# A change to a kernel

A Trainium2 kernel in Tile. Each change is traced through the code before it is run; then its result is given, and at the end why.

## The inputs

From the reference program:

~~~python
D_MODEL = 1024
BATCH = 1
SEQ = 1024
DEPTH = 1
CHUNK = 64
Q_BLOCK = 128
EPS = 1e-6
ATTN_HEADS = 16
HEAD_DIM = 64
Q_RANK = 256
KV_RANK = 128
IDX_HEADS = 16
IDX_DIM = 64
TOPK_MAX = 256
NUM_BUCKETS = 32
MAX_DISTANCE = 128
D_INNER = 2 * D_MODEL
SSD_HEADDIM = 64
SSD_HEADS = D_INNER // SSD_HEADDIM
SSD_GROUPS = 8
D_STATE = 128
CONV_W = 4
CONV_DIM = D_INNER + 2 * SSD_GROUPS * D_STATE
D_FF = -(-8 * D_MODEL // (3 * 256)) * 256
IN_SIZES = [Q_RANK, KV_RANK, IDX_DIM, IDX_HEADS, D_INNER, CONV_DIM, SSD_HEADS, D_MODEL, D_MODEL]
IN_COLS = int(sum(IN_SIZES))
IN_SPLITS = [int(v) for v in np.cumsum(IN_SIZES)[:-1]]
kernel_name = "hybrid_dsa_ssd_gated_block"
~~~

The reference program's inputs, by name, type and shape:

~~~text
x: float32 [1, 1024, 1024]
c: float32 [1, 1024]
positions: int32 [1, 1024]
ada_w: float32 [1024, 6144]
ada_b: float32 [6144]
pre_norm_mix: float32 [1024]
post_norm_mix: float32 [1024]
pre_norm_ffn: float32 [1024]
post_norm_ffn: float32 [1024]
w_in: float32 [1024, 8688]
q_norm: float32 [256]
kv_norm: float32 [128]
w_uq: float32 [256, 2048]
w_uv: float32 [16, 128, 64]
rel_bias: float32 [32, 16]
w_qidx: float32 [256, 1024]
kidx_norm: float32 [64]
conv_w: float32 [4, 4096]
conv_b: float32 [4096]
dt_bias: float32 [32]
a_log: float32 [32]
d_skip: float32 [32]
ssd_norm: float32 [2048]
w_o_attn: float32 [1024, 1024]
w_o_ssd: float32 [2048, 1024]
w_out: float32 [1024, 1024]
w_ffn_in: float32 [1024, 5632]
w_ffn_out: float32 [2816, 1024]
~~~

## The kernel

This version passes the check below. Parts that the changes do not touch are left out, as marked.

~~~python
import math
from contextlib import ExitStack, contextmanager
from itertools import zip_longest
import numpy as np
import concourse.bass as bass
import concourse.tile as tile
from concourse import mybir
F32 = mybir.dt.float32
F32R = mybir.dt.float32r
BF = mybir.dt.bfloat16
AF = mybir.ActivationFunctionType
OP = mybir.AluOpType
AX = mybir.AxisListType
P = 128
D = 1024
L = 1024
KT = D // P
NT = L // P
EPS = 1e-6
Q_RANK, KV_RANK, HEADS, HD = 256, 128, 16, 64
TOPK = 256
D_INNER, SSD_HEADS, GROUPS = 2048, 32, 8
D_FF = 2816
FT = D_FF // P
NEG = -1e30
BIGGEST = float(np.finfo(np.float32).max)
LOWEST = -BIGGEST
QC = 256
# ... lines 29 to 35 stand in the diff
POA_BOTH = 5
AT_IN_Q = 4
WARM = 8
Y_IN_Q = range(8, 12)
SK = 8
COLS = {}
_n = 0
for _name, _w in (("ada_b", 48), ("pre_mix", 8), ("post_mix", 8), ("pre_ffn", 8), ("post_ffn", 8),
                  ("q_norm", 2), ("kv_norm", 1), ("kidx_norm", 1), ("conv_b", 32), ("cw0", 32),
                  ("cw1", 32), ("cw2", 32), ("cw3", 32), ("ssd_norm", 16), ("c", 8)):
    COLS[_name] = (_n, _w)
    _n += _w
NVEC = _n
TC = dict(schedule_with_timeline_sim=True)
class Arena:
    def __init__(self, ctx, tc, tag, slots, cols):
        self.pool = ctx.enter_context(tc.tile_pool(name="arena" + tag, bufs=slots))
        self.slots, self.tag, self.cols = slots, tag, cols
    def __call__(self, name, shape=None, dt=F32):
        return self.pool.tile(list(shape or (P, self.cols)), dt, name=name, tag=self.tag, bufs=self.slots)
def build(tc, a, dbg=None, stop=99, slots=None):
    nc = tc.nc
    V, S, G, T, SP = nc.vector, nc.scalar, nc.gpsimd, nc.tensor, nc.sync
    ctx = ExitStack()
    n_slots = dict(H=32, Q=26, R=8, EV=9, raw=4, hi=3, lo=3)
    n_slots.update(slots or {})
    con = ctx.enter_context(tc.tile_pool(name="con", bufs=1))
    sm = ctx.enter_context(tc.tile_pool(name="sm", bufs=2))
    wp = ctx.enter_context(tc.tile_pool(name="wp", bufs=2))
    vp = ctx.enter_context(tc.tile_pool(name="vp", bufs=1))
    H_ = Arena(ctx, tc, "H", n_slots["H"], 512)
    Q = Arena(ctx, tc, "Q", n_slots["Q"], 512)
    R = Arena(ctx, tc, "R", n_slots["R"], 1024)
    EV = Arena(ctx, tc, "EV", n_slots["EV"], 512)
    pd = ctx.enter_context(tc.tile_pool(name="pd", bufs=3, space=bass.MemoryType.PSUM))
# ... lines 71 to 73 left out
        return pd.tile([P, 512], F32, name=name, tag="d", bufs=3)
    def bank(name):
        return ps.tile([P, 512], F32, name=name, tag="s", bufs=5)
    def f(x):
        return x.bitcast(F32)
    def half(b):
        return slice(512 * b, 512 * b + 512)
    BS = (0, 1)
    ALL = slice(0, 512)
    P3 = ((0, 0), (0, 1), (1, 0))
    def dump(key, ap, idx=None):
        if dbg is not None and key in dbg:
# ... lines 86 to 89 left out
    def in_order(*engines, behind=False):
# ... lines 91 to 94 left out
        n = next(k for k in reversed(range(len(traced))) if traced[k] is last) + 1
# ... lines 96 to 110 left out
    class Stream:
# ... lines 112 to 115 left out
        def plan(self, items):
            self.q.extend(items)
        def tile(self, part, dt):
            return wp.tile([P, self.width, P], dt, name=self.tag + "raw hi lo".split()[part],
                           tag=self.tag + str(part), bufs=self.bufs[part])
        def load(self):
# ... lines 122 to 124 left out
            self.hi = behind(S.activation(hi[:, :kt], raw[:, :kt], AF.Copy))
            self.lo = behind(self.eng[len(self.tiles) % len(self.eng)].tensor_tensor(lo[:, :kt], raw[:, :kt], f(hi[:, :kt]), op=OP.subtract))
            self.tiles.append((hi, lo))
        def next(self):
            self.used += 1
            while len(self.tiles) < min(self.used - 1 + self.ahead, len(self.q)):
                self.load()
            return self.tiles[self.used - 1]
    W = Stream("w", 4, n_slots["raw"], n_slots["hi"], n_slots["lo"], n_slots["hi"] - 1)
    def small_weights(src):
        raw, hi, lo = (wp.tile([P, 4, P], dt, name=tag, tag=tag, bufs=1)
                       for tag, dt in (("uraw", F32), ("uh", F32R), ("ul", F32R)))
        behind(SP.dma_start(raw, src))
        behind(S.activation(hi, raw, AF.Copy))
# ... lines 139 to 145 left out
    def col(name, j=0, n=1):
        o, _ = COLS[name]
# ... lines 148 to 180 left out
    def dense(outs, pcs, xs):
        for pi, ((hi, lo), k0, ks) in enumerate(pcs):
            for o, b, sl in outs:
                for i, k in enumerate(ks):
                    for wt, xi in ((hi, 0), (hi, 1), (lo, 0)):
                        T.matmul(o, wt[:, k0 + i, :], xs[k][xi][b][:, sl],
                                 start=pi == 0 and i == 0 and wt is hi and xi == 0,
                                 stop=pi == len(pcs) - 1 and i == len(ks) - 1 and wt is lo)
# ... lines 189 to 197 left out
    def wpieces(ks, n=4):
        return [(W.next(), 0, ks[i:i + n]) for i in range(0, len(ks), n)]
    def split_to(src, hi, lo, lo_eng=None):
        S.activation(hi, src, AF.Copy)
        (lo_eng or V).tensor_tensor(lo, src, f(hi), op=OP.subtract)
# ... lines 203 to 207 left out
    def rstd(sqs, n, rows=P, nt=4):
        p8 = bank("p8")
        for i, sq in enumerate(sqs):
            for t in range(nt):
                T.matmul(p8[:, t:t + 1], sq[:rows, t * P:(t + 1) * P], ones[:rows, 0:1], start=t == 0 and i == 0,
# ... lines 213 to 218 left out
    def rspread(r, nt=4):
        pt = bank("prn")
# ... lines 221 to 223 left out
    def rbank(sq, n, rows=P, nt=4):
        return rspread(rstd([sq], n, rows, nt), nt)
    X0 = [[Q(f"x{k}"), None] for k in range(KT)]
    for k in range(KT):
        (S if k in (1, 3, 5) else SP).dma_start(X0[k][0], a["xT"][k][:, half(0)])
# ... lines 229 to 235 left out
    def ada_mm(k, ts):
# ... lines 237 to 242 left out
        S.activation(acc, p[:, 0:256], AF.Copy)
# ... lines 244 to 251 left out
        return con.tile([P, 1024], F32, name="steady", tag="steady")
# ... lines 253 to 257 left out
    def ada_slow(j):
        at = col("ada_b", j)
        for h in range(2):
            t = wp.tile([P, 4, P], F32, name="adaw", tag="adaw", bufs=2).rearrange("p k m -> p (k m)")
            tc.add_manual_dep(SP.dma_start(t, a["ada_t"][j - 16][:, 512 * h:512 * h + 512]).ins, rows[1], mybir.DependencyInfo(
                mybir.DependencyClass.NoSync, mybir.DependencyReason.DATA), reason="behind")
            to = mod[:, j:j + 1] if h else sm.tile([P, 1], F32, name="adas", bufs=4)
            last = next(i for i in reversed(nc.cur_bb.bb.instructions) if i.engine == mybir.EngineType.DVE)
            tc.add_manual_dep(V.tensor_tensor_reduce(t, t, rows[0][:, 512 * h:512 * h + 512], op0=OP.mult, op1=OP.add,
                                                     scale=1.0, scalar=at, accum_out=to).ins, last.name, mybir.DependencyInfo(
# ... lines 268 to 271 left out
    rx, Hs, first = [None, None], [([None, None], [None, None]) for _ in range(KT)], {}
# ... lines 273 to 280 left out
    def x_squares(b, ks, sums):
        for k in ks:
            sq = Q("sq")
            S.activation(sq, X0[k][b], AF.Square)
            if k > 1:
                V.tensor_tensor(sq, sq, sums[k % 2], op=OP.add)
            sums[k % 2] = sq
    def k_load(k, gate=None, after=None):
        raw = EV("p1raw", (P, 3, P))
        ts = [R(f"ada{k}", (P, 4, 256)) for _ in range(2)]
        if gate is not None:
            for t in (raw[:, 0], ts[0][:, 0], ts[1][:, 0]):
                S.activation(t[:, 0:1], gate[:, 0:1], AF.Copy)
# ... lines 294 to 334 left out
    with in_order(*ORDERED):
# ... lines 336 to 338 left out
        sums = [None, None], [None, None]
        x_squares(0, range(2), sums[0])
# ... lines 341 to 345 left out
        x_squares(0, range(2, 8), sums[0])
# ... lines 347 to 349 left out
        r0 = rstd(sums[0], D)
# ... lines 351 to 355 left out
        S.activation(rx[0], pr0, AF.Copy)
        pp1 = [[(bank if t or b else bank_d)(f"pp{t}") for b in BS] for t in range(3)]
# ... lines 358 to 366 left out
        x_squares(1, range(4), sums[1])
# ... lines 368 to 370 left out
        x_squares(1, range(4, 8), sums[1])
# ... lines 372 to 375 left out
        r1 = rstd(sums[1], D)
# ... lines 377 to 381 left out
        S.activation(rx[1], pr1, AF.Copy)
# ... lines 383 to 417 left out
    pmi = [bank_d("pmi"), bank("pmi")]
    dense([(pmi[b], b, ALL) for b in BS], wpieces(ks8), Hs)
    QN = [([None, None], [None, None]) for _ in range(2)]
    KS = ([None, None], [None, None])
    lat = [[Q("lat") for b in BS] for t in range(4)]
    for t, pp in ((0, pp1[0]), (1, pp1[1]), (2, pp1[2]), (3, pmi)):
        for b in BS:
            if b:
                V.tensor_copy(lat[t][b], pp[b])
            else:
                S.activation(lat[t][b], pp[b], AF.Copy)
    misc = lat[3]
    for b in BS:
        raw, sacc = [lat[t][b] for t in range(2)], None
        for t in range(2):
            sq = Q("sq")
            S.activation(sq, raw[t], AF.Square)
            if t:
                V.tensor_tensor(sq, sq, sacc, op=OP.add)
            sacc = sq
        pr = rbank(sacc, Q_RANK)
        for t in range(2):
            V.scalar_tensor_tensor(raw[t], raw[t], col("q_norm", t), pr, op0=OP.mult, op1=OP.mult)
            QN[t][0][b], QN[t][1][b] = split(Q, raw[t], "qn", lo_eng=G)
            dump("qn", raw[t], (t, slice(None), half(b)))
    for b in BS:
        m, sq = misc[b], Q("sq")
        S.activation(sq[0:64], m[0:64], AF.Square)
        pr = rbank(sq, 64, rows=64)
        kn = Q("kn")
        V.scalar_tensor_tensor(kn[0:64], m[0:64], col("kidx_norm")[0:64], pr[0:64], op0=OP.mult, op1=OP.mult)
        hi, lo = Q("ksh", dt=F32R), Q("ksl", dt=F32R)
        for o in (0, 64):
            S.activation(hi[o:o + 64], kn[0:64], AF.Copy)
            V.tensor_tensor(lo[o:o + 64], kn[0:64], f(hi[0:64]), op=OP.subtract)
        KS[0][b], KS[1][b] = hi, lo
        dump("kn", kn[0:64], (slice(None), half(b)))
    def consts(kept):
        return (kept[:, 0:256].rearrange("p (t h) -> p t h", t=NT), kept[:, 256:512].rearrange("p (t h) -> p t h", t=NT),
                kept[:, 512:768].rearrange("p (t h) -> p t h", t=NT), kept[:, 768:896].rearrange("p (c h) -> p c h", c=NCH))
    kept = steady()
    dt, acum, decay, cdec = consts(kept)
    widx = kept[:, 896:1024].rearrange("p (t h) -> p t h", t=NT)
    tmp = [wp.tile([P, 4, P], F32, name="dt_tmp", tag="adaw", bufs=2).rearrange("p (i t) (u h) -> p i (t u) h", i=2, h=32)
           for _ in range(2)]
    xd, e, q, pl = (x[:, i] for x in tmp for i in range(2))
    dA = q
    for b in BS:
        pt = bank("pmt")
        for t in range(4):
            T.transpose(pt[:, t * P:(t + 1) * P], misc[b][:, t * P:(t + 1) * P], ident)
        pt3 = pt.rearrange("p (t c) -> p t c", t=4)
        V.tensor_scalar(widx[:, 4 * b:4 * b + 4], pt3[:, :, 96:112], 1.0 / 32.0, None, op0=OP.mult)
        V.tensor_tensor(xd[:, 4 * b:4 * b + 4], pt3[:, :, 64:96], dtb[:, None, :].to_broadcast([P, 4, 32]), op=OP.add)
    def dt_part():
        S.activation(e, xd, AF.Abs)
        i = S.activation(e, e, AF.Exp, scale=-1.0).ins.name
        nA = con.tile([P, 32], F32, name="nA")
        tc.add_manual_dep(S.activation(nA, alb, AF.Exp).ins, i, mybir.DependencyInfo(
            mybir.DependencyClass.NoSync, mybir.DependencyReason.DATA), reason="behind")
        V.tensor_scalar(q, e, 2.0, None, op0=OP.add)
        V.reciprocal(q, q)
        V.tensor_tensor(q, e, q, op=OP.mult)
        V.tensor_tensor(e, q, q, op=OP.mult)
        V.tensor_scalar(pl, e, 1.0 / 17.0, None, op0=OP.mult)
        for m in (15, 13, 11, 9, 7, 5, 3):
            V.scalar_tensor_tensor(pl, pl, 1.0 / m, e, op0=OP.add, op1=OP.mult)
        V.scalar_tensor_tensor(pl, pl, 1.0, q, op0=OP.add, op1=OP.mult)
        V.tensor_scalar(pl, pl, 2.0, None, op0=OP.mult)
        V.scalar_tensor_tensor(dt, xd, 0.0, pl, op0=OP.max, op1=OP.add)
        V.scalar_tensor_tensor(dA, dt, -1.0, nA[:, None, :].to_broadcast([P, NT, 32]), op0=OP.mult, op1=OP.mult)
        pc = bank("pcum")
        pcv = pc[:, 0:256].rearrange("p (c t h) -> p c t h", c=NCH, t=2)
        dAv = dA.rearrange("p (c t) h -> p c t h", t=2)
        T.matmul(pc[:, 0:256], tri, dA.rearrange("p t h -> p (t h)"), start=True, stop=False)
        T.matmul(pcv[:, :, 1, :], ones, dAv[:, :, 0, :], start=False, stop=True)
        ptot = bank("ptot")
        T.matmul(ptot[:, 0:128], ones, dAv[:, :, 0, :], start=True, stop=False)
        T.matmul(ptot[:, 0:128], ones, dAv[:, :, 1, :], start=False, stop=True)
        V.tensor_copy(acum.rearrange("p t h -> p (t h)"), pc[:, 0:256])
        tot = e[:, 0:NCH, :]
        V.tensor_copy(tot.rearrange("p c h -> p (c h)"), ptot[:, 0:128])
        V.tensor_tensor(decay.rearrange("p (c t) h -> p c t h", t=2), tot[:, :, None, :].to_broadcast([P, NCH, 2, 32]),
                        acum.rearrange("p (c t) h -> p c t h", t=2), op=OP.subtract)
        S.activation(decay, decay, AF.Exp)
        S.activation(cdec, tot, AF.Exp)
        for b in BS:
            pa = bank("pacT")
            for t in range(4):
                T.transpose(pa[0:32, t * P:(t + 1) * P], acum[:, 4 * b + t, :], ident)
            for dst, fn in ((d_ac, AF.Copy), (d_ea, AF.Exp)):
# ... lines 509 to 519 left out
    V.tensor_tensor(rbias, rbias, rlast, op=OP.subtract)
    pb = bank("ptbl")
    T.matmul(pb[0:16, 0:384], rbias, onehot, start=True, stop=True)
    S.activation(tbl, pb[0:16, 0:384], AF.Copy)
# ... lines 524 to 529 left out
    acc = {i: (Q if i < 4 else R)(f"acc{i}") for i in range(QT0, NT)}
    for c in range(8):
        if c % 2 == 0:
            wq = small_weights(a["w_qidx"][c // 2])
        pq = [bank("pqi") for b in BS]
        dense([(pq[0][:, 256:512], 0, slice(256, 512)), (pq[1], 1, ALL)], [(wq, 2 * (c % 2), [0, 1])], QN)
        qss = []
        for hh in range(2):
            o, oo = 64 * hh, 64 - 64 * hh
            qs = []
            for b in BS:
                t = Q("qs", dt=F32R)
                cl = slice(256, 512) if b == 0 else ALL
                pv = pq[b][o:o + 64, cl]
                S.activation(t[o:o + 64, cl], pv, AF.Copy)
                V.tensor_tensor(t[oo:oo + 64, cl], pv, f(t[o:o + 64, cl]), op=OP.subtract)
                qs.append(t)
            qss.append(qs)
        for hh in range(2):
            qs = qss[hh]
            hd = 2 * c + hh
            for i in range(QT0, NT):
                n = (i + 1) * P
                st = qs[i // 4][:, (i % 4) * P:(i % 4 + 1) * P]
                rel = R("rel")
                for b in range(-(-n // 512)):
                    w_ = min(512, n - 512 * b)
                    pr = bank("prel")
                    for x in range(2):
                        T.matmul(pr[:, 0:max(w_, 256)], st, KS[x][b][:, 0:max(w_, 256)], start=x == 0, stop=x == 1)
# ... lines 560 to 565 left out
    uvraw = [Q("uvraw") for _ in range(2)]
# ... lines 567 to 569 left out
    for b in BS:
# ... lines 571 to 575 left out
        dump("kv", kv, (slice(None), half(b)))
    for x in range(2):
        uvp = split(Q, uvraw[x], "uv")
        for j in range(NT):
            pv = bank("pv")
# ... lines 581 to 583 left out
            S.activation(t, pv, AF.Copy)
            SP.dma_start(d_v[4 * x:4 * x + 4, :, j, :].rearrange("a p n -> p a n"), t.rearrange("p (a n) -> p a n", a=4))
    TINY = 2.0 ** -126
    class Ranked:
        def __init__(self, tiles, eng):
            self.tiles, self.eng = tiles, eng
            self.n = [(i + 1) * P for i in tiles]
            for name in ("c", "ce", "cand", "cnt", "kk", "ks", "sg", "tm"):
                setattr(self, name, sm.tile([P, len(tiles)], F32, name=name + "_", tag=name + eng, bufs=1))
            self.junk = Q("junk", (P, 1024), BF)
            self.small = V
        def rows(self):
            return [(x, acc[i][:, 0:self.n[x]]) for x, i in enumerate(self.tiles)]
        def count(self, op, at, eng):
            for x, y in self.rows():
# ... lines 599 to 602 left out
                else:
                    S.activation(jk, y, AF.Sign, scale=-1.0, bias=a_, accum_out=o)
# ... lines 605 to 613 left out
        def start(self):
            for (x, y), i in zip(self.rows(), self.tiles):
                V.memset(y[0:64, self.n[x] - 64:self.n[x]], LOWEST)
                dump("iscore", y, (i, slice(None), slice(0, self.n[x])))
# ... lines 618 to 620 left out
            for x, y in self.rows():
# ... lines 622 to 649 left out
        def mark(self):
            for x, y in self.rows():
# ... lines 652 to 654 left out
            for x, d in self.rows():
# ... lines 656 to 664 left out
    for i in range(QT0, NT):
# ... lines 666 to 670 left out
    for _ in zip_longest(*(g.bits() for g in groups)):
        pass
    for g in groups:
        g.mark()
    if dbg is not None and "mk" in dbg:
        for i in MK:
            n = (i + 1) * P
            t = R("t")
            V.tensor_copy(t[:, 0:n], MK[i])
            dump("mk", t[:, 0:n], (i, slice(None), slice(0, n)))
    if stop <= 2:
        ctx.close()
        return
    qscale = KV_RANK ** -0.5
    def biases(hp, u):
        if u == U_ORDER[0]:
            att["nb"] = load_bias(hp)
        out = []
        for i in (2 * u, 2 * u + 1):
            n = (i + 1) * P
            nw = min(n, 256)
            nm = Q("nm", (P, 2, 256))
            mk = MK[i][:, n - nw:n] if i in MK else dmask[:, 256 - nw:256]
            j = G.tensor_tensor(nm[:, :, 0:nw], att["nb"][:, :, 256 - nw:256], mk[:, None, :].to_broadcast([P, 2, nw]), op=OP.add)
            if hp == 0 and u in U_ORDER[:2]:
                tc.add_manual_dep(j.ins, W.lo, mybir.DependencyInfo(
                    mybir.DependencyClass.NoSync, mybir.DependencyReason.DATA), reason="behind")
# ... lines 698 to 711 stand in the diff
        for t in range(2):
            i = 2 * u + t
            n = (i + 1) * P
            near = max(0, n - 256)
            nw = n - near
# ... lines 717 to 723 stand in the diff
                    if hh == 0:
                        pair = R("lg")
                    lg = pair[:, half(hh)]
                mx = sm.tile([P, 4], F32, name="mx", bufs=6)
                pb_ = {}
                for o_, w_ in ((a_, n - a_),) + (((0, a_),) if a_ else ()):
                    p = bank("plg")
                    w2 = max(w_, 256)
                    for x, (qi, ki) in enumerate(P3):
                        T.matmul(p[:, 0:w2], st[qi], KVT[ki][:, o_:o_ + w2], start=x == 0, stop=x == 2)
                    pb_[o_] = p
                parts = [(a_, near, n, nm[:, hh, 0:nw])]
                if near > a_:
                    parts.append((a_, a_, near, MK[i][:, a_:near]))
                if a_:
                    parts.append((0, 0, a_, MK[i][:, 0:a_]))
                m = 3e38
                for x, (o_, s_, e_, add) in enumerate(parts):
                    V.tensor_tensor_reduce(lg[:, s_:e_], pb_[o_][:, s_ - o_:e_ - o_], add, op0=OP.add, op1=OP.min,
                                           scale=-1.0, scalar=m, accum_out=mx[:, x:x + 1])
                    m = mx[:, x:x + 1]
                S.activation(lg[:, 0:n], lg[:, 0:n], AF.Exp, scale=-1.0, bias=m, accum_out=rr[:, 2 * t + hh:2 * t + hh + 1])
                out[hh, t] = lg
                yield
    def att_out(hp, u, vt, PR):
        V.reciprocal(PR["rr"], PR["rr"])
        r2 = sm.tile([P, 2, 2, 64], F32, name="r2", bufs=1)
        G.tensor_copy(r2, PR["rr"].rearrange("p (t h) -> p t h", t=2)[:, :, :, None].to_broadcast([P, 2, 2, 64]))
        po = bank("po")
# ... lines 753 to 755 left out
        def turn(j):
            ts = (0, 1) if j < last else (1,)
            sl = slice(ts[0], 2)
            pt = (bank if j % 2 else bank_d)("pt")
            ptv = pt.rearrange("p (h t n) -> p h t n", h=2, t=2)
            for hh in range(2):
                for t in ts:
                    T.transpose(ptv[:, hh, t, :], PR[hh, t][:, j * P:(j + 1) * P], ident)
# ... lines 764 to 766 left out
            else:
                S.activation(pc[:, :, sl], ptv[:, :, sl], AF.Copy)
# ... lines 769 to 774 left out
        for j in range(last + 1):
            pc, sl = parts.pop(j)
            for hh in range(2):
                T.matmul(pov[64 * hh:64 * hh + 64, sl], vt[:, j, 64 * hh:64 * hh + 64], pc[:, hh, sl],
                         start=j == 0, stop=j == last, skip_group_check=True)
        rb = sm.tile([P, 256], F32, name="rb", bufs=1)
        S.activation(rb, po[:, 256:512], AF.Copy)
# ... lines 782 to 784 left out
    def weave(x, nx, y, ny, z=iter(()), nz=0, lead=1):
        i = j = k = 0
        while i < nx or j < ny:
            if j >= ny or (i < nx and i * ny <= j * nx * lead):
                next(x, None)
                i += 1
            else:
                next(y, None)
                j += 1
            while k < nz and k * (nx + ny) < nz * (i + j):
                next(z, None)
                k += 1
        for g in (x, y):
            for _ in g:
# ... lines 799 to 804 left out
    att = {}
    def attention(steps, beside, fill, nf):
        ahead = biases(*steps[0])
        for n, s_ in enumerate(steps + [None]):
            nxt = iter(())
            if s_ is not None:
                hp, u = s_
                if u == U_ORDER[0]:
                    vt = vp.tile([P, NT, P], F32, name="vt", bufs=1)
                    SP.dma_start(vt, d_v[hp])
                    att["w"] = small_weights(a["w_uq"][hp]), vt
                uq, vt = att["w"]
                PR = {}
                nms, ahead = ahead, biases(*steps[n + 1]) if n + 1 < len(steps) else None
                nxt = att_scores(u, uq, nms, PR)
            prev = att.get("prev")
            out, turns = (att_out(*prev), 2 * prev[1] + 2) if prev else (iter(()), 0)
            order = [nxt]
            for i in range(4):
                order += [out] * (-(-(i + 1) * turns // 4) - order.count(out)) + [nxt]
            order.append(out)
            k = 0
            for i, g in enumerate(order):
                next(g, None)
                if n and i in (2, 5, 8):
                    next(slow, None)
                while k < nf[n] and k * len(order) < nf[n] * (i + 1):
                    next(fill, None)
                    k += 1
# ... lines 834 to 843 stand in the diff
        dense([(p[b], b, ALL) for b in BS], wpieces(ks8), Hs)
        return p
    def gate(c, dst, fn, scale=1.0):
        p = wide(c)
        for b in BS:
            t = EV("g")
            S.activation(t, p[b], fn, scale=scale)
            SP.dma_start(dst[:, half(b)], t)
    def conv(ch, dst):
        p = wide(17 + ch)
        ts = [EV("cv") for b in BS]
        for b in BS:
            S.activation(ts[b], p[b], AF.Identity, bias=col("conv_b", ch), scale=col("cw3", ch))
        for s, nm_ in ((1, "cw2"), (2, "cw1"), (3, "cw0")):
            w = col(nm_, ch)
            V.scalar_tensor_tensor(ts[0][:, s:], p[0][:, :512 - s], w, ts[0][:, s:], op0=OP.mult, op1=OP.add)
            V.scalar_tensor_tensor(ts[1][:, :s], p[0][:, 512 - s:], w, ts[1][:, :s], op0=OP.mult, op1=OP.add)
            V.scalar_tensor_tensor(ts[1][:, s:], p[1][:, :512 - s], w, ts[1][:, s:], op0=OP.mult, op1=OP.add)
        return [(ts[b], dst[:, half(b)]) for b in BS]
    def conv_out(outs):
        for t, dst in outs:
            S.activation(t, t, AF.Silu)
            SP.dma_start(dst, t)
    def group_tiles(g):
        return (16 + g, d_bc[g, 0]), (24 + g, d_bc[g, 1]), (2 * g, d_xs[2 * g]), (2 * g + 1, d_xs[2 * g + 1])
    KH = FT // 2
    d_t = dr.tile([4, 4, P, KH, P], F32, name="d_t")
    units = iter([(c, k0) for c in range(4) for k0 in (0, 4, 8)])
    sum_bufs = []
    def weight_sums(c, k0):
        if not sum_bufs:
            both = vp.tile([P, NT, P], F32, name="vt", bufs=1)
            sum_bufs.extend([wp.tile([P, 4, P], F32, name="adaw", tag="adaw", bufs=2) for _ in range(2)]
                            + [both[:, 0:4], both[:, 4:8]])
        n = min(4, KH - k0)
        b11, b12, b21, b22 = (x[:, 0:n] for x in sum_bufs)
        for x, t, o in ((b11, c, 0), (b12, 4 + c, 0), (b22, 4 + c, KH), (b21, c, KH)):
            tc.add_manual_dep(SP.dma_start(x, a["w_ffn_out"][t][:, o + k0:o + k0 + n]).ins, W.issue, mybir.DependencyInfo(
                mybir.DependencyClass.NoSync, mybir.DependencyReason.DATA), reason="behind")
        G.tensor_tensor(b11, b12, b11, op=OP.subtract)
        G.tensor_tensor(b12, b22, b12, op=OP.subtract)
        G.tensor_tensor(b22, b22, b11, op=OP.subtract)
        G.tensor_tensor(b21, b22, b21, op=OP.subtract)
        for i, x in enumerate((b11, b22, b12, b21)):
            SP.dma_start(d_t[i, c][:, k0:k0 + n], x)
    def ssd_sums():
        for c in range(4):
            for k0 in (0, 4):
                x, y, z = (EV("wsum", (P, 4, P)) for _ in range(3))
                def load(d, t, o):
                    tc.add_manual_dep(SP.dma_start(d, a["w_o_ssd"][t][:, o + k0:o + k0 + 4]).ins, ada_after[0], mybir.DependencyInfo(
                        mybir.DependencyClass.NoSync, mybir.DependencyReason.DATA), reason="behind")
                def store(i, d):
                    SP.dma_start(d_s[i, c][:, k0:k0 + 4], d)
                load(x, c, 0)
                load(y, 4 + c, 0)
                load(z, 4 + c, SK)
                yield
                G.tensor_tensor(x, y, x, op=OP.subtract)
                store(0, x)
                yield
                G.tensor_tensor(y, z, y, op=OP.subtract)
                store(2, y)
                yield
                G.tensor_tensor(z, x, z, op=OP.subtract)
                store(1, z)
                load(x, c, SK)
                yield
                G.tensor_tensor(x, x, z, op=OP.add)
                store(3, x)
    sums = ssd_sums()
# ... lines 915 to 920 stand in the diff
        w = wpieces(ks8)
        ends = sm.tile([P, 3], F32, name="ends")
        def tap(t, p, b, s, nm_):
            c = col(nm_, ch)
            V.scalar_tensor_tensor(t[:, s:], p[:, :512 - s], c, t[:, s:], op0=OP.mult, op1=OP.add)
            if b:
                V.scalar_tensor_tensor(t[:, :s], ends[:, 3 - s:], c, t[:, :s], op0=OP.mult, op1=OP.add)
        def first(t, p, b):
            S.activation(t, p, AF.Identity, bias=col("conv_b", ch), scale=col("cw3", ch))
            if b == 0:
                V.tensor_copy(ends, p[:, 509:512])
            tap(t, p, b, 1, "cw2")
        def others(t, p, b):
            tap(t, p, b, 2, "cw1")
            tap(t, p, b, 3, "cw0")
        def end(t, p, b):
            th = EV("th")
            S.activation(th, t, AF.Tanh)
            V.scalar_tensor_tensor(t, th, 1.0, t, op0=OP.add, op1=OP.mult)
            SP.dma_start(dst[:, half(b)], t)
        for b in BS:
            p, t = bank_d("pw"), EV("cv")
            for _ in dense_steps(p, b, w, Hs):
                if pend:
                    pend.pop(0)()
                yield
            pend.extend(lambda f_=f_, t=t, p=p, b=b: f_(t, p, b) for f_ in (first, others, end))
            pend.pop(0)()
            yield
    def gate_steps(c, dst):
        W.plan(col_tile(a["w_in"][c]))
        w = wpieces(ks8)
        for b in BS:
            p = bank_d("pw")
            yield from dense_steps(p, b, w, Hs)
            t = EV("g")
            S.activation(t, p, AF.Tanh, scale=0.5)
            SP.dma_start(dst[:, half(b)], t)
            yield
    def woven():
        for kind in WOVEN:
            if kind == "a":
                t = next(n_a)
                yield from gate_steps(49 + t, d_sga[t])
            else:
                tiles = group_tiles(next(n_x))
                for t in tiles:
                    yield from conv_steps(*t)
    n_x, n_z, n_a = iter(range(GROUPS)), iter(range(16)), iter(range(8))
    for kind in FILL:
        if kind == "x":
            conv_group(next(n_x))
        elif kind == "z":
            t = next(n_z)
# ... lines 975 to 982 stand in the diff
                rows.append(ada_rows())
        else:
            t = next(n_a)
            gate(49 + t, d_sga[t], AF.Tanh, 0.5)
    rows.append(W.issue)
    halved = col("conv_b", 0, 5 * 32)
    V.tensor_scalar(halved, halved, 0.5, None, op0=OP.mult)
# ... lines 990 to 1001 stand in the diff
    kept = steady()
    SP.dma_start(kept[:, 0:896], d_kept)
    dt, acum, decay, cdec = consts(kept)
    state = con.tile([P, GROUPS, 256], F32, name="state", tag="mk")
    ysq = [Q("ysq") for b in BS]
    exps = [None]
    y_stores, ya_stores = {}, {}
    def sp_behind(ins, stores, n):
        if n in stores:
            tc.add_manual_dep(ins.ins, stores[n], mybir.DependencyInfo(
                mybir.DependencyClass.NoSync, mybir.DependencyReason.DATA), reason="behind")
    def ssd_in(c, g, out):
        n = NCH * g + c
        hs = slice(4 * g, 4 * g + 4)
        cl = slice(QC * c, QC * c + QC)
        ld = R("ld", (P, 4, 256))
        bc, xs = ld[:, 0:2], ld[:, 2:4]
        sp_behind(SP.dma_start(bc, d_bc[g].rearrange("j p l -> p j l")[:, :, cl]), y_stores, n - 4)
        sp_behind(SP.dma_start(xs, d_xs[2 * g:2 * g + 2].rearrange("j p l -> p j l")[:, :, cl]), y_stores, n - 4)
        out["bc"], out["xs"] = bc, xs
        BT, CT = bc[:, 0], bc[:, 1]
        al = R("al", (P, 4, QC))
        sp_behind(SP.dma_start(al, d_ac[c, hs][None].to_broadcast([P, 4, QC])), y_stores, n - 4)
        late_ = Q("M")
        Mv = [al[:, 0:2], al[:, 2:4], late_.rearrange("p (h l) -> p h l", h=4)]
        for h in range(4):
            hd = 4 * g + h
            S.activation(Mv[2][:, h], al[:, h, 128:256], AF.Relu, scale=-1.0, bias=acum[:, 2 * c + 1, hd:hd + 1])
            S.activation(al[:, h], al[:, h], AF.Relu, scale=-1.0, bias=acum[:, 2 * c, hd:hd + 1])
        exps[0] = [S.activation(m, m, AF.Exp, scale=-1.0).ins.name for m in (al, Mv[2])]
        yield
        pcb = bank("pcb")
# ... lines 1034 to 1041 left out
        px = bank("px")
# ... lines 1043 to 1050 left out
        if c < NCH - 1:
            pbn = bank("pbn")
# ... lines 1053 to 1055 left out
            S.activation(bn.rearrange("p t n -> p (t n)"), pbn[:, 0:256], AF.Copy)
            Xd = Q("Xd", (P, 2, 4, 64))
            G.tensor_tensor(Xd, X, decay[:, 2 * c:2 * c + 2, hs, None].to_broadcast([P, 2, 4, 64]), op=OP.mult)
            out["bn"], out["Xd"] = bn, Xd
        yield
    def ssd_out(c, g, z):
        hs = slice(4 * g, 4 * g + 4)
        cl = slice(QC * c, QC * c + QC)
        X, M, xs, CT = z["X"], z["M"], z["xs"], z["bc"][:, 1]
        st = state[:, g]
        if (4 * g + c) % 3 == 1:
            zcf, ytf = (wp.tile([P, 4, P], F32, name="zy", tag="adaw", bufs=2).rearrange("p k m -> p (k m)") for _ in range(2))
        else:
            zy = vp.tile([P, NT, P], F32, name="vt", bufs=1).rearrange("p k m -> p (k m)") if (4 * g + c) % 3 == 0 else R("zy")
# ... lines 1070 to 1078 left out
        pyd = bank("pyd")
# ... lines 1080 to 1084 left out
        if c < NCH - 1:
            pst = bank("pst")
# ... lines 1087 to 1089 left out
        if c:
            pyo = bank("pyo")
            for j in range(2):
                T.matmul(pyo[:, 256 * j:256 * j + 256], st[:, 128 * j:128 * j + 128], CT, start=True, stop=True)
# ... lines 1094 to 1104 left out
        if c == 0:
            S.activation(st, pst[:, 0:256], AF.Copy)
        elif c < NCH - 1:
            G.tensor_tensor(st.rearrange("p (h n) -> p h n", h=4), st.rearrange("p (h n) -> p h n", h=4),
                            cdec[:, c, hs, None].to_broadcast([P, 4, 64]), op=OP.mult)
            V.tensor_tensor(st, st, pst[:, 0:256], op=OP.add)
        yield
    def squares(c, g, z):
# ... lines 1113 to 1116 left out
        for j in range(2):
            ya_ = ysq[c // 2][:, QC * (c % 2):QC * (c % 2) + QC]
            if g == 0 and j == 0:
                S.activation(ya_, sq[:, j], AF.Copy)
            else:
                V.tensor_tensor(ya_, ya_, sq[:, j], op=OP.add)
    YO = [[None] * SK for _ in range(8)]
# ... lines 1124 to 1127 left out
    def y_parts(i, j, src, where, scale=None, eng=V):
        hi, lo = where("yh", dt=F32R), where("yw", dt=F32R)
        if scale is None:
            ins = S.activation(hi, src, AF.Copy)
            eng.tensor_tensor(lo, src, f(hi), op=OP.subtract)
        else:
            ins = S.activation(hi, src, AF.Copy, scale=scale)
            V.scalar_tensor_tensor(lo, src, scale, f(hi), op0=OP.mult, op1=OP.subtract)
# ... lines 1136 to 1150 left out
    def beside():
        AT = [([None, None], [None, None]) for _ in range(KT)]
# ... lines 1153 to 1157 left out
        def at_split(b, ks, where, raws):
            def one(t, k):
                hi, lo = where("ath", dt=F32R), where("atl", dt=F32R)
                behind_exps(S.activation(hi, t, AF.Copy).ins)
# ... lines 1162 to 1168 left out
        def along(run, jobs):
            jobs = list(jobs)
            for _ in run:
# ... lines 1172 to 1179 left out
        def gate_run(t, b, w):
# ... lines 1181 to 1183 left out
            anchor(S.activation(g, p, AF.Tanh, scale=0.5))
# ... lines 1185 to 1195 left out
        def two_tiles(src, ts):
            W.plan(col_tile(src[ts[0]]) + col_tile(src[ts[1]])[:1])
            return [wpieces(ks8), [(W.next(), 0, ks8[:4]), (small_weights(src[ts[1]][:, 4:8]), 0, ks8[4:])]]
# ... lines 1199 to 1219 left out
        for ts, bs in [((t,), BS) for t in range(2, POA_BOTH)] + [(range(POA_BOTH, 8), (b,)) for b in BS]:
            for t in ts:
                W.plan(col_tile(a["w_o_attn"][t]))
                w = wpieces(ks8)
                for b in bs:
                    n = 4 * (bs == (1,))
                    yield from along(poa_run(t, b, w), [y_jobs.pop(0) for _ in range(n)])
    def y_place(k):
        return Q if k in Y_IN_Q else H_
    filler = beside() if stop != 3 else iter(())
    with in_order(mybir.EngineType.PE):
        prev = done = None
        for n, s_ in enumerate([(c, g) for g in range(GROUPS) for c in range(NCH)] + [None]):
# ... lines 1233 to 1235 left out
            for _ in range(0 if s_ else 4):
                next(filler, None)
            for i, g in enumerate(steps):
                next(g)
                if i == 0 and done:
                    squares(*done)
                while k < nf and (i >= (0, 3, 5)[k] if nf == 3 else k * len(steps) < nf * (i + 1)):
                    next(filler, None)
# ... lines 1244 to 1246 left out
        for _ in filler:
            pass
    if stop <= 3:
        for k in range(16):
            for b in BS:
                t = EV("ydump")
                SP.dma_start(t, d_y[k][:, half(b)])
                dump("y", t, (k, slice(None), half(b)))
# ... lines 1255 to 1264 left out
    after = {}
# ... lines 1266 to 1275 left out
        V.scalar_tensor_tensor(sb, sb, 1.0, rys[b], op0=OP.add, op1=OP.mult)
    def merge_out(t, b, src, sb, ld, where=None):
        V.tensor_tensor(sb, src, sb, op=OP.mult)
        V.tensor_tensor(sb, sb, ld, op=OP.add)
        hi, lo = (where("mg", dt=F32R), where("mg", dt=F32R)) if where else in_r("mg")
        i1 = S.activation(hi, sb, AF.Copy).ins
        i2 = V.tensor_tensor(lo, sb, f(hi), op=OP.subtract).ins
        MG[b][t] = ([hi] * 2, [lo] * 2)
        after[i1.engine], after[i2.engine] = i1.name, i2.name
# ... lines 1285 to 1290 left out
    def mixed(b, MG, out):
        mix, sacc, two = [], None, []
        for t in range(8):
            if b == 1 and t < 2:
                if t == 0:
                    for order in ((4, 5, 6, 7, 0, 1, 2), (0, 1, 2, 4, 5, 6, 7)):
                        p, w = bank_d("pot"), wpieces(ks8)
                        dense_some(p, w, MG, order, True, False)
                        two.append((p, w))
# ... lines 1300 to 1307 left out
            S.activation(mx_, p, AF.Copy, scale=0.5)
            S.activation(sq, p, AF.Square, scale=0.5)
# ... lines 1310 to 1312 left out
            mix.append(mx_)
            if t == 7:
                out.extend((mix, sacc))
            yield
    def residual_steps(b, mix, sacc, x1, n=8):
# ... lines 1318 to 1321 left out
        def x_load(t):
            xs.append(Q("xr"))
# ... lines 1324 to 1326 left out
        for t in range(8):
# ... lines 1328 to 1341 left out
            x1.append(xr)
# ... lines 1343 to 1354 left out
        return i, V.scalar_tensor_tensor(lo, src, m, f(hi), op0=OP.add, op1=OP.subtract)
# ... lines 1356 to 1389 left out
    first_w = W.next()
# ... lines 1391 to 1394 left out
    vts = vp.tile([P, NT, P], F32, name="vt", bufs=1).rearrange("p (i k) n -> p i (k n)", i=2)
    p1s = [vts[:, 0], vts[:, 1]] + [wp.tile([P, 4, P], F32, name="p1s", tag="adaw", bufs=2).rearrange("p k m -> p (k m)")
                                    for _ in range(2)]
    u2s, u4s, banks, gates = [mk4[:, i] for i in range(4)], [], {}, {}
    def both_sums(k):
        def work(x):
            y21, y22 = x[:2]
            S.activation(y21, y21, AF.Copy, scale=col("ssd_norm", k))
            V.scalar_tensor_tensor(y21, y22, col("ssd_norm", SK + k), y21, op0=OP.mult, op1=OP.add)
            if k % 2 == 0:
                S2.append(R("s2", (P, 2, 512)))
# ... lines 1406 to 1448 left out
    def ahead_of(x):
        if x in tasks and x not in loaded:
            loaded[x] = [load() for load, _ in tasks[x]]
    def ssd_step(x, nxt):
        i, c = x
        ahead_of(x)
        for (_, work), got in zip(tasks[x], loaded[x]):
# ... lines 1456 to 1458 left out
        w = [first_w if x == (1, 0) else W.next(), W.next()]
        start = i in (1, 2, 7)
        if start:
            banks[{1: 0, 2: 1, 7: 2}[i], c] = (bank_d if i == 2 else bank)("pos")
# ... lines 1463 to 1467 left out
        if i == 1:
            S.activation(p1s[c], p, AF.Copy)
        elif i == 2:
            V.tensor_tensor(p1s[c], p, p1s[c], op=OP.add)
        elif i == 6:
            S.activation(u2s[c], p, AF.Copy)
        elif i == 5:
            u4s.append(Q("u4"))
            S.activation(u4s[c], p, AF.Copy)
# ... lines 1477 to 1488 left out
    def ry(b):
        rys[b] = wp.tile([P, 4, P], F32, name="rys", tag=("uraw", "uh")[b], bufs=1).rearrange("p k m -> p (k m)")
        r = rstd([ysq[b]], D_INNER)
        yield
        S.activation(rys[b], rspread(r), AF.Copy)
        yield
    x1, y1 = [], []
    with in_order(mybir.EngineType.PE):
        norm = [ry(0), ry(1)]
        W.eng[:] = [V]
        for n, x in enumerate(SEQ):
            ssd_step(x, (SEQ + SEQ1)[n + 1])
            if n in (3, 5, 7, 10):
                next(norm[n >= 7])
        out = []
        for t, _ in enumerate(mixed(0, MG[0], out)):
# ... lines 1505 to 1507 left out
        for n, x in enumerate(SEQ1):
            ssd_step(x, (SEQ1 + [None])[n + 1])
            next(rest)
        out = []
        for t, _ in enumerate(mixed(1, MG[1], out)):
            for _ in range((1, 1, 0, 1, 1, 0, 0, 0)[t]):
                next(rest)
            if t == 4:
                ffn_input(x1)
    def w_tile(part, name):
        return wp.tile([P, 4, P], F32, name=name, tag="w" + str(part), bufs=(n_slots["raw"], n_slots["hi"], n_slots["lo"])[part])
# ... lines 1519 to 1523 left out
    def w_parts(src):
        w = R("wr", (P, 2, 4, P), F32R)
        S.activation(w[:, 0], src, AF.Copy)
# ... lines 1527 to 1533 left out
    def first_two(a11, a12):
        p = bank("p0")
        product(p, w_parts(a11), "11", True)
        p1 = EV("p1")
        S.activation(p1, p, AF.Copy)
# ... lines 1539 to 1541 left out
    held, lower_n, sum_n, ahead = {}, [0], [0], [None]
    def sum_tile(name):
        tag, bufs = SUMS[sum_n[0] % 5]
        sum_n[0] += 1
        return wp.tile([P, 4, P], F32, name=name, tag=tag, bufs=bufs)
    def lower(t):
        ws = []
        for nm, h in (("a21", 0), ("a22", 1)):
            tag, bufs = LOWER[lower_n[0] % 5]
            lower_n[0] += 1
            r = wp.tile([P, 4, P], F32, name=nm, tag=tag, bufs=bufs)
            SP.dma_start(r, a["w_ffn_in"][FT + t][:, 4 * h:4 * h + 4])
            ws.append(r)
        return ws
    LOWER = [("w1", n_slots["hi"])] * 3 + [("adaw", 2)] * 2
    SUMS = [("w2", n_slots["lo"])] * 3 + [("uh", 1), ("ul", 1)]
    def early(ts):
        for t in ts:
            if t == EARLY - KEPT - 1:
                low_w = [lower(EARLY - KEPT + i) for i in range(KEPT)]
            if t == EARLY - 1:
                both = vp.tile([P, NT, P], F32, name="vt", bufs=1)
                raw = [both[:, 4 * h:4 * h + 4] for h in BS]
# ... lines 1565 to 1569 left out
            p, p1 = bank("p0"), EV("p1")
            product(p, w[0], "11", True)
            S.activation(p1, p, AF.Copy)
# ... lines 1573 to 1584 left out
    def gate_up(t):
# ... lines 1586 to 1588 left out
        if t in held:
            p, (p1, g0, _, _) = bank("p0"), held[t]
        elif t < EARLY:
            p, p1, g0 = bank("p0"), EV("p1"), EV("g0")
# ... lines 1593 to 1604 left out
        V.tensor_tensor(s2, s1, a11, op=OP.subtract)
        product(p, w_parts(s2), "2", p1 is not None)
        g1 = EV("g1")
        if p1 is None:
            S.activation(g1, p, AF.Copy)
        else:
            V.tensor_tensor(g1, p, p1, op=OP.add)
        p5 = bank("p5")
        product(p5, w_parts(s1), "1", True)
        u1 = EV("u1")
        if p1 is None:
            S.activation(u1, p5, AF.Copy)
        else:
            V.tensor_tensor(u1, p5, p1, op=OP.add)
        V.tensor_tensor(a21, a11, a21, op=OP.subtract)
        product(p, w_parts(a21), "3", False)
        V.tensor_tensor(u1, p, u1, op=OP.add)
        V.tensor_tensor(a12, a12, s2, op=OP.subtract)
        product(p5, w_parts(a12), "22", False)
        V.tensor_tensor(g1, p5, g1, op=OP.add)
        S.activation(g1, g1, AF.Silu)
        V.tensor_tensor(g1, g1, u1, op=OP.mult)
# ... lines 1627 to 1635 left out
    with in_order(mybir.EngineType.PE, behind=True):
        fill, rest = early(range(EARLY)), residual_steps(1, *out, y1)
        for n in (2, 1, 12, 4):
            for _ in range(n):
                next(fill)
            next(rest)
        next(rest, None)
        ffn_sums(x1, y1)
        parts_eng[0] = G
        for _ in fill:
# ... lines 1646 to 1649 left out
    vts = vp.tile([P, NT, P], F32, name="vt", bufs=1).rearrange("p (i k) n -> p i (k n)", i=2)
    mk4 = con.tile([P, 4, 512], F32, name="mk4", tag="mk")
    qs = [Q("aq") for _ in range(26)]
# ... lines 1653 to 1665 left out
    xs = [[] for _ in range(7)]
# ... lines 1667 to 1674 left out
    def raw_a(*which):
        ts = [EV("al") for _ in which]
# ... lines 1677 to 1679 left out
    def parts(i, src, anchored=False):
        hi, lo = pair()
        xs[i].append((hi, lo))
        ins = S.activation(hi, src, AF.Copy)
        if anchored:
            held_to(ins)
        V.tensor_tensor(lo, src, f(hi), op=OP.subtract)
# ... lines 1687 to 1689 left out
        held_to(V.tensor_tensor(S2[k], x21, x22, op=OP.add))
        V.tensor_tensor(S2[k], S2[k], x11, op=OP.subtract)
        if k < len(S3):
            V.tensor_tensor(S3[k], x11, x21, op=OP.subtract)
    def sums(k):
        return lambda: raw_a((k, 1), (KH + k, 1), (k, 0)), lambda x: sum_of(k, *x)
    def plain_sums(k):
# ... lines 1697 to 1699 left out
        return sums(k)[0], work
# ... lines 1701 to 1719 left out
    thirds = [slice(3 * i, min(3 * i + 3, KH)) for i in range(4)]
    shared = (2, 3, 6, 9)
    second = [plain_sums(k) if k in shared else x for k, x in zip(ks, plain(2, KH, 1))]
    between = [[sums(4), sums(5)], [sums(7)], [sums(8), sums(10)], []]
    tasks = []
    for main, extra in ((plain(1, KH, 0), [[sums(0)], [], [sums(1)], []]), (second, [[]] * 4), ([sum2(k) for k in ks], between),
# ... lines 1726 to 1728 left out
    slots_hi = [("w1", n_slots["hi"])] * 3 + [("adaw", 2)] * 2
    slots_lo = [("w2", n_slots["lo"])] * 3 + [("uh", 1), ("ul", 1)]
    pieces = []
    def ffn_w(src, k0, where=None):
# ... lines 1733 to 1737 left out
        else:
            hi, lo = (wp.tile([P, 4, P], F32R, name=nm, tag=tag, bufs=bufs)
                      for nm, (tag, bufs) in (("fwh", slots_hi[i % 5]), ("fwl", slots_lo[i % 5])))
            pieces.append(k0)
# ... lines 1742 to 1760 left out
    def outputs(b, c0, cn, r, share, end):
        cl = slice(512 * b + c0, 512 * b + c0 + cn)
# ... lines 1763 to 1771 left out
    with in_order(mybir.EngineType.PE):
        for k in ks:
            parts(0, raw_a((k, 0))[0])
        loaded = [[load() for load, _ in tasks[0]]]
        srcs = low, high[0:4], d_t[3], d_t[1], d_t[2], d_t[0], high[4:8]
        def step(i, c):
            n = 4 * i + c
            loaded.append([load() for load, _ in tasks[n + 1]])
            for (_, work), x in zip(tasks[n], loaded[n]):
                work(x)
            return [ffn_w(srcs[i][c], k0) for k0 in KP] if n < 26 else None
        def products(i, alloc=None):
            for c in range(4):
                ws = step(i, c)
                for _ in whole(banks[c], ws, xs[i], ALL, alloc is not None):
                    pass
                yield c, banks[c]
        def four(alloc):
            return [(bank_d if i < alloc else bank)("pfo") for i in range(4)]
        banks = four(0)
        for c, p in products(0, 0):
            mark(S.activation(p1s[c], p, AF.Copy))
        for c, p in products(1):
            S.activation(fv[0][c], p, AF.Copy)
            sacc[0] = squared(p, sacc[0])
        banks = four(3)
        for c, p in products(2, 3):
            mark(S.activation(p4s[c], p, AF.Copy))
# ... lines 1800 to 1811 left out
        for c in range(2):
            for _ in whole(banks[c], step(6, c), xs[6], ALL, False):
# ... lines 1814 to 1821 left out
        for sl in (slice(0, 256), slice(256, 512)):
# ... lines 1823 to 1849 left out
def arrays_of(inp):
# ... lines 1851 to 1865 left out
    uq = pack(g["w_uq"]).reshape(8, 2, P, 2, P).transpose(0, 2, 1, 3, 4).reshape(8, P, 4, P)
    out["w_uq"] = np.ascontiguousarray(uq)
# ... lines 1868 to 1901 left out
~~~

## The check

Each version is built for the chip and then run in the instruction-level simulator with its race detector on. The run must end, and the outputs must be finite and agree with the reference within bounds. A version can fail by a data race, a semaphore race, a deadlock, NaN or inf, wrong values, a read of memory that it has not written, or a refusal by the build. The simulator fills memory that was never written with NaN and refuses most reads of bytes that still belong to an earlier tile. Tile gives a tile its slot at its first write; tiles of one tag take their slots in the order in which the code first writes them, while other ready work may be reordered; a deadlock over slots is found when the kernel is built. The race detector takes semaphore waits and drains, with what follows from them, as order. Queue order serves between TensorE's matmuls and transposes, except in the row-tile case below; on another engine it does not order a compute instruction's write after an earlier compute instruction's read, whatever the distance. It also counts as data races, when nothing orders them, two engines on one PSUM bank and 32-partition quadrant, reads included; two matmuls from different row tiles of one tiling mode into one bank and quadrant; and two Pool instructions in which different Q7 cores both read or both write the same 16 partitions, the cores being counted from each operand's start partition. A wait on an engine's compute instruction covers its earlier compute instructions. Most reads of SBUF or PSUM bytes last written under another tensor's name are refused, padding included.

## Change 1, to the kernel above

~~~diff
--- before.py
+++ after.py
@@ -29,7 +29,7 @@
 ORDERED = (mybir.EngineType.PE, mybir.EngineType.Activation, mybir.EngineType.DVE)
 FILL = "xxxxx" + "z" * 16 + "a" * 8
 WOVEN = "XXX"
-U_ORDER = (0, 2, 1, 3)
+U_ORDER = (0, 1, 2, 3)
 NCH = L // QC
 EARLY = 20
 KEPT = 2
@@ -698,14 +698,16 @@
             out.append(nm)
         return out
     def att_scores(u, uq, nms, out):
-        pq = bank("puq")
-        for hh in range(2):
-            dense([(pq[:, 256 * hh:256 * hh + 256], u // 2, slice(256 * (u % 2), 256 * (u % 2) + 256))],
-                  [(uq, 2 * hh, [0, 1])], QN)
-        qh, ql = Q("qh", dt=F32R), Q("ql", dt=F32R)
-        S.activation(qh, pq, AF.Copy, scale=qscale)
-        V.scalar_tensor_tensor(ql, pq, qscale, f(qh), op0=OP.mult, op1=OP.subtract)
-        QQ = (qh, ql)
+        if u % 2 == 0:
+            att["q"] = []
+            for hh in range(2):
+                pq = bank("puq")
+                dense([(pq, u // 2, ALL)], [(uq, 2 * hh, [0, 1])], QN)
+                qh, ql = Q("qh", dt=F32R), Q("ql", dt=F32R)
+                S.activation(qh, pq, AF.Copy, scale=qscale)
+                V.scalar_tensor_tensor(ql, pq, qscale, f(qh), op0=OP.mult, op1=OP.subtract)
+                att["q"].append((qh, ql))
+        QQ = att["q"]
         rr = sm.tile([P, 4], F32, name="rr", bufs=4)
         out["rr"] = rr
         yield
@@ -717,7 +719,7 @@
             nm = nms[t]
             a_ = max(256, n - 512) if n > 512 else 0
             for hh in range(2):
-                st = [QQ[x][:, 256 * hh + 128 * t:256 * hh + 128 * t + 128] for x in range(2)]
+                st = [QQ[hh][x][:, 128 * (i % 4):128 * (i % 4) + 128] for x in range(2)]
                 if u >= 2:
                     lg = R("lg")
                 else:
@@ -834,10 +836,12 @@
             if s_ is not None:
                 att["prev"] = (hp, u, vt, PR)
             beside()
-    rows = []
+    rows, turn_ = [], [0]
     slow = (x for j in range(16, 48) for x in ada_slow(j))
     def ada_next():
-        next(sums, None)
+        turn_[0] += 1
+        if turn_[0] > 4:
+            next(sums, None)
     def wide(c):
         W.plan(col_tile(a["w_in"][c]))
         p = [bank_d("pw") for b in BS]
@@ -915,6 +919,8 @@
     def conv_group(g):
         for t in group_tiles(g):
             conv_out(conv(*t))
+            if g > 1:
+                weight_sums(*next(units))
     pend = []
     def conv_steps(ch, dst):
         W.plan(col_tile(a["w_in"][17 + ch]))
@@ -975,8 +981,6 @@
             if t == 0:
                 dt_part()
             gate(1 + t, d_z[t], AF.Silu)
-            if t > 3:
-                weight_sums(*next(units))
             if t == 3:
                 ada_after = [W.issue]
             if t == 12:
@@ -990,12 +994,12 @@
     units = [(hp, u) for hp in range(8) for u in U_ORDER]
     fill = woven()
     with in_order(mybir.EngineType.PE):
-        attention(units, ada_next, fill, [3] * 33)
+        attention(units, ada_next, fill, [2, 2, 4, 4] * 8 + [0])
         for _ in fill:
             pass
         while pend:
             pend.pop(0)()
-    for _ in range(35):
+    for _ in range(39):
         ada_next()
     for _ in slow:
         pass
~~~

### Trace

1. Hunks in order.
- H1: `U_ORDER` becomes (0, 1, 2, 3). It sets the order of the attention steps and the tests in `biases`.
- H2: `att_scores` projects q once per pair of u. It uses two `puq` banks (tag "s") and four Q tiles kept in `att["q"]`.
- H3: `st` is sliced from `QQ[hh][x]` at column 128*(i % 4).
- H4: `ada_next` skips `next(sums)` for four calls.
- H5: `weight_sums` is called in `conv_group` for g > 1. It touches tags "vt" (bufs=1) and "adaw" (bufs=2), and `d_t`.
- H6: the call is removed from the "z" branch.
- H7: the fill counts become [2, 2, 4, 4]*8+[0], and the tail loop goes from 35 to 39.

2. H2 and H3, values. For u=0 the tiles are i=0,1, with b=0 and columns 0:128, 128:256. For u=1 they are i=2,3, columns 256:384, 384:512 of the same tile. u=2 recomputes with b=1; i=4,5 gives 0:256, and u=3 gives 256:512. The old code took token slice 256*(u%2)+128*t of half u//2, which is the same tokens. Each `pq` is one full bank of 512 fp32, with `start` on its first matmul only, and `qh`, `ql` are written over all 512 columns. Is `att["q"]` rebound before the odd step reads it? The `order` list calls `nxt` five times, matching the 1+4 yields, so a step's scores are fully traced within its step. With the even u always directly before the odd u, the read finds the right tiles. ScalarE and VectorE read one bank, but the VectorE op also reads `f(qh)`, so it follows the ScalarE write.

3. H2, Q slots. Four q tiles now live across two steps in place of two across one. The Q tag has 26 slots. Live beside them are at least QN (2×2×2 = 8 tiles) and `nm` for the current and next step (4), giving 16 with q. At an even step the old four are already dead once the odd step's matmuls finish. The homes of KVT and `pc` are left out, so the total cannot be formed. A margin of 10 remains on the printed part.

4. H1, `biases`. `u == U_ORDER[0]` is still u=0. The manual edges move to u in (0, 1); they are NoSync edges behind the already traced `W.lo`. R demand: steps u=2 and u=3 are now adjacent. Step u=2 holds four `lg` until `att_out` in the next step, where u=3 takes four more: 4+4 = 8 of `R=8`. `att_out` of u=2 depends on nothing in u=3's scores, but PE is in order: u=3's logit matmuls are interleaved with the transposes that free u=2's tiles only at the last turns. Eight slots suffice if no other R tile is live. `acc[4..7]` are R tiles, and whether MK aliases them stands in omitted lines 666 to 670. Before the change the peak was u=2 with u=1, 4+2 = 6. The reuse of tag "mk" for `state` points to a separate mask buffer. The question remains open, with zero margin.

5. H5, unit count. FILL has five "x", so g=0..4. g>1 gives g=2,3,4 with four tiles each, 12 calls. `units` holds 4×3 = 12 entries, the same as t=4..15 before. The name `units` is rebound only after the FILL loop.

6. H5, the "adaw" slots. The first `weight_sums` call now comes at g=2, ahead of every "z" step. It creates two "adaw" tiles, `sum_bufs[0:2]`, first written by the DMAs into `b11` and `b12`. The tag has `bufs=2`. Who holds those slots at that point? `tmp = [wp.tile(..., name="dt_tmp", tag="adaw", bufs=2) ... for _ in range(2)]`, with `xd, e` in tmp[0] and `q, pl` in tmp[1].
- tmp[0] is first written early, by `V.tensor_tensor(xd[:, 4 * b:4 * b + 4], ...)`. It holds slot 1 until `dt_part` has read `xd` and `e`.
- tmp[1] is first written inside `dt_part`, by `V.tensor_scalar(q, e, 2.0, ...)`, called at `if t == 0` of the "z" branch.

7. Order of first writes in the tag. Before: tmp[0], tmp[1], b11's tile, b12's tile; both sum tiles waited for `dt_part`, which was traced earlier and needed nothing from them. After: tmp[0], b11's tile, b12's tile, tmp[1]. Run by hand:
- tmp[0] takes slot 1.
- `sum_bufs[0]` takes slot 2.
- `sum_bufs[1]` waits for a free slot.
- tmp[1] waits behind `sum_bufs[1]`.

8. Can slot 1 be released? tmp[0]'s last readers include `V.tensor_tensor(q, e, q, op=OP.mult)` and `V.scalar_tensor_tensor(dt, xd, 0.0, pl, ...)`. Both need tmp[1], which is written only after `sum_bufs[1]`. So slot 1 stays held until `sum_bufs[1]` has a slot.

9. Can slot 2 be released? `sum_bufs[0]` is kept in `sum_bufs` for all 12 calls. Already in the first call, `G.tensor_tensor(b11, b12, b11, op=OP.subtract)` reads `b12`, which lives in `sum_bufs[1]`. So slot 2 also stays held until `sum_bufs[1]` has a slot. Even with tmp[1] allowed to overtake `sum_bufs[1]`, tmp[0] and `sum_bufs[0]` would fill both slots, tmp[0] needing tmp[1] and `sum_bufs[0]` needing `sum_bufs[1]`. Each pair needs two slots at once and each holds one. The cycle follows from the traced order and not from timing. The printed FILL loop and `conv_group` hold no earlier call of `dt_part`, and the diff leaves it at t == 0.

10. H5, "vt". `both` (bufs=1) is written by the DMAs into `b21`, `b22` and released after the twelfth call, before attention's first `vt`. No earlier printed user of the tag exists. G reads follow the loads by Tile's dependencies, and `d_t` is fully written for k0 = 0, 4, 8 with n = 4, 4, 3 of KH = 11.

11. H4. Calls of `ada_next`: 33 in attention plus 39, less 4 skipped, gives 68, equal to the old 33+35. `ssd_sums` has 4×2×4 = 32 yields and needs 33 calls to finish. All stores to `d_s` are traced.

12. H7. The fill sum is 12×8 = 96 against 99 before. `for _ in fill: pass` drains the remainder, and `nf` has 33 entries for n=0..32. Only the interleaving shifts.

13. Weighing. Steps 2, 5, 10, 11 and 12 close on printed lines. Steps 3 and 4 leave slot pressure open; that would also show as a slot deadlock, and later in the program. Steps 6 to 9 give a cycle on "adaw" that holds on every schedule: tmp[0] and `sum_bufs[0]` occupy both slots while each waits for a tile that has none. The forecast is a deadlock over slots, found when the kernel is built, before any simulation.

Verdict before the run: it deadlocks (chance of passing: 5 in 100).

### Result

The version deadlocked.

~~~text
DeadlockException: Deadlock detected!
Tile steady_5426 (needed by I-5427, InstDMACopy from kernel.py::255) is waiting for a slot of tag 'steady' (without tag= or offset=, a tile's tag is its name) of pool 'con' (bufs=1); all of that tag's slots are held by steady_882.
Tile uraw_7357 (needed by I-7360, InstDMACopy from kernel.py::137) is waiting for a slot of tag 'uraw' (without tag= or offset=, a tile's tag is its name) of pool 'wp' (bufs=1); all of that tag's slots are held by uraw_6723.
Tile uh_6724 (needed by I-6727, InstActivation from kernel.py::138) is waiting for a slot of tag 'uh' (without tag= or offset=, a tile's tag is its name) of pool 'wp' (bufs=1); all of that tag's slots are held by uh_6187.
Tile adaw_3474 (needed by I-3476, InstDMACopy from kernel.py::885) is waiting for a slot of tag 'adaw' (without tag= or offset=, a tile's tag is its name) of pool 'wp' (bufs=2); all of that tag's slots are held by adaw_3473, dt_tmp_883.
Tile vt_6184 (needed by I-6185, InstDMACopy from kernel.py::816) is waiting for a slot of tag 'vt' (without tag= or offset=, a tile's tag is its name) of pool 'vp' (bufs=1); all of that tag's slots are held by vt_3472.
Tile whi_4687 (needed by I-4690, InstActivation from kernel.py::125) is waiting for a slot of tag 'w1' of pool 'wp' (bufs=3); all of that tag's slots are held by whi_4613, whi_4619, whi_4681.
Tile pw_4611 (needed by I-4636, InstMatmult from kernel.py::186) is waiting for a slot of tag 'd' of pool 'pd' (bufs=3); all of that tag's slots are held by pw_4542, pw_4543, pw_4610.
Tile wraw_4822 (needed by I-4825, InstDMACopy from kernel.py::124) is waiting for a slot of tag 'w0' of pool 'wp' (bufs=4); all of that tag's slots are held by wraw_4686, wraw_4748, wraw_4754, wraw_4816.
If the tiles on a line above must be live at the same time, raise bufs= for their tag or give some of them another tag.
  line 1901, in kernel: with tile.TileContext(nc, **TC) as tc:
~~~

## Trying a fix

Steps 6 to 9 found this fault. `adaw_3474` is `sum_bufs[1]`; its two slots are held by `adaw_3473`, which is `sum_bufs[0]`, and `dt_tmp_883`, which is `tmp[0]`. The other seven lines wait behind it. The repair tried here traces `dt_part` before the first `weight_sums`, keeping the sums beside the convolutions.

~~~diff
--- before.py
+++ after.py
@@ -918,4 +918,6 @@
     sums = ssd_sums()
     def conv_group(g):
+        if g == 2:
+            dt_part()
         for t in group_tiles(g):
             conv_out(conv(*t))
@@ -979,6 +981,4 @@
         elif kind == "z":
             t = next(n_z)
-            if t == 0:
-                dt_part()
             gate(1 + t, d_z[t], AF.Silu)
             if t == 3:
~~~

First writes in `adaw` return to `tmp[0]`, `tmp[1]`, `sum_bufs[0]`, `sum_bufs[1]`, and nothing in `dt_part` needs a sum tile, so both temporaries retire. Its inputs are traced before the fill, though some lines of it are left out. The open risk is attention: adjacent steps 2 and 3 may need all eight `R` slots, and four q tiles press on `Q`. Turn 4 frees two `lg` tiles before the third new one, which makes a pass likely. Chance of passing: 77 in 100.

The patched version passed the check.

The run confirms that tracing `dt_part` at g=2 breaks the cycle; it does not show each of the "other seven lines" to wait behind `adaw_3474`, and the patched version was not run on a chip. The patch cures the fault for the check and gives up only the place of `dt_part` at t == 0. That its inputs precede the fill, and the count of turns, rest on left-out lines. Raising `bufs` of `adaw` is untested.

## Why change 1 failed

The rule comes from the message and the code: tiles of one tag that must be live together cannot outnumber `bufs`. Two groups that each need every slot have to take turns.

In the original kernel `dt_part` (t == 0) was traced before the first sum (t == 4), so the two pairs used the slots in turn. The patched version restores that order at g == 2, and the slot shortage is real.

On a chip. The build stops while the instructions are being ordered, so no program exists and nothing reaches a chip.

The trace in hindsight. Steps 6 to 9 decided it. The message does not list `tmp[1]` as waiting, so that part of steps 7 and 8 follows from the code alone.

One detail of step 8 is false: the two reads it quotes are not among the last of `tmp[0]`. `tot` lies in `e`, and `S.activation(cdec, tot, AF.Exp)` reads it after them in `dt_part`. The conclusion of step 8 stands.

Recounts hold: 3×4 = 12 calls, 33+39−4 = 68, 32 yields, 96 against 99.

Steps 3 and 4 rested on left-out lines (homes of KVT, `pc` and MK; the yields of `att_out`). The patched version keeps the new `U_ORDER`, the four q tiles, Q=26 and R=8, and it passed, so neither doubt is a second fault.

To carry over. When a call that first writes tiles of a shared tag is moved earlier, list that tag's tiles in order of first write and mark which are still held by later readers. If two groups each need all `bufs` slots at once and the first writes of one now fall between those of the other, the build deadlocks.
